# A change to a kernel

A Trainium2 kernel in raw Bass. Each change is traced through the code before it is run; then its result is given, and at the end why.

## The inputs

From the reference program:

~~~python
D_MODEL = 2048
BATCH = 1
SEQ = 256
DEPTH = 2
CHUNK = 64
Q_BLOCK = 128
FOX_HEAD_DIM = 128
FOX_HEADS = D_MODEL // (2 * FOX_HEAD_DIM)
FOX_WIDTH = FOX_HEADS * FOX_HEAD_DIM
CONV_CHANNELS = D_MODEL - FOX_WIDTH
CONV_WIDTH = 31
IN0_WIDTH = 3 * FOX_WIDTH + FOX_HEADS + 2 * CONV_CHANNELS
GDN_HEAD_DIM = 128
GDN_QK_HEADS = D_MODEL // GDN_HEAD_DIM
GDN_V_HEADS = 2 * GDN_QK_HEADS
GDN_QK_WIDTH = GDN_QK_HEADS * GDN_HEAD_DIM
GDN_V_WIDTH = GDN_V_HEADS * GDN_HEAD_DIM
GDN_QKV_WIDTH = 2 * GDN_QK_WIDTH + GDN_V_WIDTH
SHORT_CONV = 4
IN1_WIDTH = GDN_QKV_WIDTH + GDN_V_WIDTH + 2 * GDN_V_HEADS
D_FF = -(-8 * D_MODEL // (3 * 256)) * 256
N_EVEN = (DEPTH + 1) // 2
N_ODD = DEPTH // 2
NORM_EPS = 1e-6
kernel_name = "hybrid_fox_conformer_gdn_trunk"
~~~

The reference program's inputs, by name, type and shape:

~~~text
x: float32 [1, 256, 2048]
norm_mix0: float32 [1, 2048]
w_in0: float32 [1, 2048, 5128]
fgate_bias0: float32 [1, 8]
conv_w0: float32 [1, 31, 1024]
conv_b0: float32 [1, 1024]
conv_ln_g0: float32 [1, 1024]
conv_ln_b0: float32 [1, 1024]
w_out0: float32 [1, 2048, 2048]
norm_mix1: float32 [1, 2048]
w_in1: float32 [1, 2048, 12352]
short_conv1: float32 [1, 4, 8192]
a_log1: float32 [1, 32]
dt_bias1: float32 [1, 32]
o_norm1: float32 [1, 128]
w_out1: float32 [1, 4096, 2048]
norm_ffn: float32 [2, 2048]
w_gate: float32 [2, 2048, 5632]
w_up: float32 [2, 2048, 5632]
w_down: float32 [2, 5632, 2048]
final_norm: float32 [2048]
~~~

## The kernel

This version passes the check below. Parts that the changes do not touch are left out, as marked.

~~~python
import math
from contextlib import ExitStack
import concourse.bass as bass
from concourse import mybir
F32 = mybir.dt.float32
F32R = mybir.dt.float32r
BF16 = mybir.dt.bfloat16
ALU = mybir.AluOpType
ACT = mybir.ActivationFunctionType
AX = mybir.AxisListType
P = 128
T = 256
# ... lines 13 to 15 left out
GW = 512
GM = GW // P
# ... lines 18 to 20 left out
HEADS0 = 8
# ... lines 22 to 24 left out
GLU_COL = F_COL + HEADS0
# ... lines 26 to 29 left out
SV = V_HEADS // SETS
# ... lines 31 to 35 left out
class Group:
    def __init__(self, w, col, rhs, kind, kc=4, row=0, step=0, at=0, norm=None, k0=0):
        self.w, self.col, self.rhs, self.kind = w, col, rhs, kind
        self.kc, self.row, self.step, self.at, self.norm, self.k0 = kc, row, step, at, norm, k0
class Segment:
    def __init__(self, name, n, groups, deltanet=False, unrolled=False):
        self.name, self.n, self.groups, self.unrolled = name, n, groups, unrolled
        self.deltanet = deltanet
        self.scaled_of = [b for b, g in enumerate(groups) if g.kind not in ("resid", "fox2")]
        self.summed_of = [b for b, g in enumerate(groups) if g.kind != "fox2"]
        self.conv_of = [b for b, g in enumerate(groups) if g.kind[:5] in ("gdn_q", "gdn_k", "gdn_v")]
        self.silu_of = [b for b, g in enumerate(groups) if g.kind.startswith("gdn")]
# ... lines 48 to 51 left out
    def count(self, base, which):
        return base + len(which) * self.i + which.index(self.b)
    @property
    def scaled(self):
        return self.count(self.s.scaled, self.s.scaled_of)
    @property
    def summed(self):
        return self.count(self.s.summed, self.s.summed_of)
    @property
    def conv(self):
        return self.count(self.s.conv, self.s.conv_of)
    @property
    def silu(self):
        return self.count(self.s.silu, self.s.silu_of)
    @property
    def starts(self):
        return isinstance(self.i, int) and self.i == 0 and self.b == 0
def plan():
    def ffn(layer, norm):
        def gu(p, n):
            c = p * 2048
            return Segment(f"gu{p}", n, [
                Group(f"gate{layer}", c, "x", "gate", step=GW, norm=norm),
                Group(f"up{layer}", c, "x", "up", step=GW, at=p)])
        def down(p, final=None):
            kc = 4 if p < 2 else 3
            return Segment(f"down{p}", 4, [
                Group(f"down{layer}", 0, f"h{p % 2}", "resid", kc=kc, row=p * 2048, step=GW, norm=final, at=p)])
        return [gu(0, 4), gu(1, 4), down(0), gu(2, 3), down(1), down(2, norm + 1)]
    def z(j):
        return [Group("in1", 8192 + 1024 * j, "x", "gdn_z0", step=1024),
                Group("in1", 8192 + 1024 * j + GW, "x", "gdn_z1", step=1024)]
    def qkv(j):
        return [Group("in1", GW * j, "x", "gdn_q", step=GW, norm=2),
                Group("in1", 2048 + GW * j, "x", "gdn_k", step=GW),
                Group("in1", 4096 + 1024 * j, "x", "gdn_v0", step=1024),
                Group("in1", 4096 + 1024 * j + GW, "x", "gdn_v1", step=1024)]
# ... lines 89 to 96 stand in the diff
             Segment("in1_last", 1, z(SETS - 1) + [Group("out1", GW * n, "x", "resid", at=n) for n in range(4)],
                     deltanet=True),
             Segment("out1b", 4, [Group("out1", 0, "h0", "resid", row=2048, step=GW, norm=3)])]
    segs += ffn(1, 3)
    at = resid = pair = scaled = conv = silu = summed = 0
    for n, s in enumerate(segs):
        s.first, s.scaled, s.conv, s.silu = at, scaled, conv, silu
        at += s.n * len(s.groups)
        scaled += s.n * len(s.scaled_of)
        conv += s.n * len(s.conv_of)
        silu += s.n * len(s.silu_of)
        s.summed = summed
        summed += s.n * len(s.summed_of)
        s.next_kc = segs[n + 1].groups[0].kc if n + 1 < len(segs) else 0
        s.resid, s.pair = resid, pair
        resid += s.n * sum(g.kind == "resid" for g in s.groups)
        if s.groups[0].kind == "gate":
            pair += s.n
    return segs
def trunk(nc, x, norm_mix0, w_in0, fgate_bias0, conv_w0, conv_b0, conv_ln_g0, conv_ln_b0, w_out0,
          norm_mix1, w_in1, short_conv1, a_log1, dt_bias1, o_norm1, w_out1,
          norm_ffn, w_gate, w_up, w_down, final_norm, og_save, g_rows, l_diag, x_diag, out):
    weights = {"in0": w_in0[0], "out0": w_out0[0], "in1": w_in1[0], "out1": w_out1[0]}
    for layer in range(2):
        weights[f"gate{layer}"] = w_gate[layer]
        weights[f"up{layer}"] = w_up[layer]
        weights[f"down{layer}"] = w_down[layer]
    segs = plan()
    seg_of = {}
    for n, s in enumerate(segs):
        seg_of.setdefault(s.name, []).append(s)
    n_groups = sum(s.n * len(s.groups) for s in segs)
    ctx = ExitStack()
    with ctx:
        top = [0]
        def region(size):
            at = top[0]
# ... lines 134 to 143 left out
        raw = sb("raw", [P, NCH, 4, GW])
        w_hi = sb("w_hi", [P, 2, 4, GW], F32R)
        w_lo = sb("w_lo", [P, 2, 4, GW], F32R)
# ... lines 147 to 176 left out
        qT = sb("qT", [P, HEADS0, T], at=h1)
        kT = sb("kT", [P, HEADS0, T], at=h1 + 8192)
        v_tok = sb("v_tok", [P, HEADS0, TT, P], at=h1 + 16384)
        ncT = sb("ncT", [HEADS0, T], at=h1 + 24576)
        logf = sb("logf", [P, TT, HEADS0], at=h1 + 25600)
        cq = sb("cq", [P, TT, HEADS0], at=h1 + 25664)
# ... lines 183 to 212 left out
        I = sb("I", [P, SV, 3, P], at=h_at + 53248)
# ... lines 214 to 227 left out
        acc = ctx.enter_context(nc.psum_tensor("acc", [P, GM, GW], F32))
# ... lines 229 to 245 left out
        conv_start, conv_act, conv_added = sem("conv_start"), sem("conv_act"), sem("conv_added")
        ln_pe, ln_dve, ln_act = sem("ln_pe"), sem("ln_dve"), sem("ln_act")
        fx_scores, fx_turned, fx_out = sem("fx_scores"), sem("fx_turned"), sem("fx_out")
        fx_biased, fx_masked, fx_max, fx_exp = sem("fx_biased"), sem("fx_masked"), sem("fx_max"), sem("fx_exp")
        fx_recip, fx_normed, fx_copied = sem("fx_recip"), sem("fx_normed"), sem("fx_copied")
        fx_hi, fx_lo, ln_hi, ln_lo = sem("fx_hi"), sem("fx_lo"), sem("ln_hi"), sem("ln_lo")
# ... lines 252 to 265 left out
        def rhs_of(g):
            return {"x": xs, "h0": hs[0], "h1": hs[1]}[g.rhs][:, g.k0:]
        def walk(eng, visit, peel_first=True):
            before = None
            for s in segs:
                last = len(s.groups) - 1
                def round_(i, before, end):
                    for b in range(last + 1):
                        kc = s.next_kc if end and b == last else s.groups[(b + 1) % (last + 1)].kc
                        here = Place(s, i, b)
                        visit(here, before, kc)
                        before = here
                lo = int(peel_first or s.first == 0)
                hi = s.n if s.next_kc == s.groups[0].kc else s.n - 1
                if s.unrolled:
# ... lines 281 to 299 left out
        def resid_no(here):
            return here.s.resid + (here.g.at if here.s.name == "in1_last" else here.i)
# ... lines 302 to 316 left out
        def tick(steps, n=1):
            for _ in range(n):
                next(steps[0], None)
        def is_first(G):
            return isinstance(G, int) and G == 0
        def sync_program(sp_e):
            sp_e.dma_start(stage[:], x.rearrange("o (t p) d -> p (o t) d", p=P)).then_inc(x_in, 16)
            def load(here, before, kc):
                g, G = here.g, here.G
                w = weights[g.w]
                for c in range(NCH):
                    if not is_first(G):
                        sp_e.wait_ge(lo_ready, 8 * G + 2 * c - 6)
                    r0 = g.row + c * g.kc * P
                    col = bass.ds(g.col + g.step * here.i, GW)
                    sp_e.dma_start(raw[:, c, 0:g.kc], w[r0:r0 + g.kc * P, col].rearrange("(k p) n -> p k n", p=P))\
# ... lines 333 to 339 left out
        def pool_program(pool):
# ... lines 341 to 371 left out
            def post(here):
                s, i, g, G = here.s, here.i, here.g, here.G
                if g.kind == "resid":
                    R = resid_no(here)
                    for m in range(GM):
                        pool.wait_ge(acc_free, 4 * G + m + 1)
                        apart(pool)
                        row = resid_row(here, m)
                        nc.gpsimd.tensor_tensor(row, row, ut[:, m], ALU.add).then_inc(resid_added, 1)
                    if g.norm is not None:
                        for m in range(GM):
                            n = 16 * g.norm + 4 * i + m
                            pool.wait_ge(resid_added, 4 * R + m + 1)
                            pool.wait_ge(sq_added, n)
                            apart(pool)
                            row = resid_row(here, m)
                            nc.gpsimd.tensor_tensor(sq_one[:], row, row, ALU.mult).then_inc(sq_made, 1)
                            pool.wait_ge(sq_made, n + 1)
                            nc.gpsimd.tensor_tensor(sq_acc[:], sq_acc[:], sq_one[:], ALU.add).then_inc(sq_added, 1)
                if g.kind == "glu_gate":
                    pool.wait_ge(glu_sig, i + 1)
                    nc.gpsimd.tensor_tensor(u_pad[:, 4 * i:4 * i + 4, CONV_W - 1:], gt[:], ut[:],
                                            ALU.mult).then_inc(glu_made, 1)
                if g.kind == "up":
                    q = s.pair + i
                    pool.wait_ge(gate_silu, q + 1)
                    pool.wait_ge(scaled, here.scaled + 1)
                    nc.gpsimd.tensor_tensor(ut[:], gt[:], ut[:], ALU.mult).then_inc(h_prod, 1)
                    pool.wait_ge(h_prod, q + 1)
                    apart(pool)
                    hb = hs[g.at % 2]
                    hi = hb[:, bass.ds(4 * i, 4), 0, :]
                    nc.gpsimd.tensor_copy(hi, ut[:]).then_inc(h_hi, 1)
                    pool.wait_ge(h_hi, q + 1)
                    apart(pool)
                    nc.gpsimd.tensor_tensor(hb[:, bass.ds(4 * i, 4), 1, :], ut[:], hi.bitcast(F32),
                                            ALU.subtract).then_inc(h_ready, 1)
# ... lines 409 to 415 stand in the diff
                if here.starts and g.kind == "resid" and g.norm is not None:
# ... lines 417 to 423 stand in the diff
                if s.name == "in1_first" and b == 3:
                    pool.wait_ge(gg_act, 5)
                    pool.wait_ge(gg_dve, 4)
                    pool.dma_start(g_rows[0].rearrange("(h n) -> h n", n=3 * P), row_l[:].rearrange("h t c -> h (t c)"))\
                        .then_inc(rows_out, 16)
                    pool.dma_start(g_rows[1].rearrange("(h n) -> h n", n=3 * P), row_i[:].rearrange("h t c -> h (t c)"))\
                        .then_inc(rows_out, 16)
                    pool.wait_ge(rows_out, 32)
                if s.deltanet:
                    if b == 0:
                        steps[0] = gdn_pool(pool, set_of(here))
                    if s.name == "in1_last" and b == 2:
                        all_heads(pool, gd_pe, NP * (SETS - 1) + P_KQ)
                        pool.dma_start(qk_in[:].rearrange("p a b t -> p (a b) t"), og_rows(0)).then_inc(og_back, 16)
                    for c in range(NCH):
                        tick(steps, 6)
                        if s.name == "in1_last" and b == 2 and c == 0:
                            pool.wait_ge(og_ready, 2)
                            pool.dma_start(qk_in[:].rearrange("p a b t -> p (a b) t"), og_rows(1)).then_inc(og_back, 16)
                    if b == len(s.groups) - 1:
                        for _ in steps[0]:
                            pass
                        if s.name == "in1_last":
                            pool.dma_start(og_old[:], og_rows(2)).then_inc(og_back, 16)
            walk(pool, visit)
        def scalar_program(act):
            def split_hi(G, c, kc, h):
                if kc == 1 and h == 1:
                    return
                act.wait_ge(raw_in[c], 16 * G + 16)
                if not (isinstance(G, int) and G == 0 and c < 2):
                    if c == 1:
                        act.wait_ge(acc_ready, 4 * G)
                    else:
                        act.wait_ge(w_used, 3 * G + (c - 1 if c else 0))
                k = slice(0, min(2, kc)) if h == 0 else slice(2, kc)
                nc.scalar.activation(w_hi[:, c % 2, k], raw[:, c, k], ACT.Copy).then_inc(hi_ready, 2 if kc == 1 else 1)
# ... lines 461 to 473 left out
            def post(here):
# ... lines 475 to 481 left out
                if g.kind == "resid" and g.norm in (1, 2, 3):
                    n = 4 * g.norm + i
# ... lines 484 to 489 left out
                    dst = xs if c < 4 else hs[0]
                    a = 4 * (c % 2)
                    nc.scalar.activation(dst[:, k:k + 4, 0, :], src[:, a:a + 4], ACT.Copy).then_inc(og_hi, 1)
            rows = [(norm_mix0, G_MIX0, 16), (norm_mix1, G_MIX1, 16), (norm_ffn, G_FFN0, 32),
                    (final_norm, G_FINAL, 16), (conv_b0, CB, 8), (conv_ln_g0, LG, 8), (conv_ln_b0, LB, 8),
                    (o_norm1, ON, 1)]
            for src, r, n in rows:
                flat = src if len(src.shape) == 1 else src.rearrange("a b -> (a b)")
                act.dma_start(vrow[r:r + n, 0, :], flat.rearrange("(a b) -> a b", b=P)).then_inc(const_in, 16)
            cw = conv_w0[0].rearrange("w (c p) -> (w c) p", p=P)
            act.dma_start(vrow[0:124, 1, :], cw[0:124]).then_inc(const_in, 16)
            act.dma_start(vrow[0:124, 2, :], cw[124:248]).then_inc(const_in, 16)
            sw = short_conv1[0].rearrange("w (c p) -> (w c) p", p=P)
            act.dma_start(vrow[:, 3, :], sw[0:128]).then_inc(const_in, 16)
            act.dma_start(vrow[:, 4, :], sw[128:256]).then_inc(const_in, 16)
            act.dma_start(brow[:, 0:8], fgate_bias0).then_inc(const_in, 16)
            act.dma_start(brow[:, 8:40], a_log1).then_inc(const_in, 16)
            act.dma_start(brow[:, 40:72], dt_bias1).then_inc(const_in, 16)
            act.dma_start(wsm[:, :, 0:HEADS0], w_in0[0, :, F_COL:F_COL + HEADS0]
                           .rearrange("(k p) n -> p k n", p=P)).then_inc(wsm_in[0], 16)
            act.wait_ge(const_pe, 6)
            nc.scalar.activation(vec[:], aux[0][:, 0:NVEC], ACT.Copy).then_inc(const_cp, 1)
            nc.scalar.activation(conv_w[:].rearrange("p w c -> p (w c)"), aux[1][:, 0:248], ACT.Copy).then_inc(const_cp, 1)
            nc.scalar.activation(short_w[:].rearrange("p w c -> p (w c)"), aux[2][:, 0:256], ACT.Copy).then_inc(const_cp, 1)
            nc.scalar.activation(bias[:], aux[3][:, 0:72], ACT.Copy).then_inc(const_cp, 1)
            for k in range(0, KT, 2):
                act.wait_ge(x_trans, k // 2 + 1)
                for h in range(2):
                    nc.scalar.activation(xT[:, k + h], acc[:, (k // 2) % 4, h * T:(h + 1) * T], ACT.Copy)\
                        .then_inc(x_copied, 1)
            act.wait_ge(const_step, N_CONST)
            for c in range(4):
                act.wait_ge(xn_ready, c + 1)
                nc.scalar.activation(xs[:, 4 * c:4 * c + 4, 0, :], xn[:, c % 2], ACT.Copy).then_inc(xsh_ready, 1)
            split_hi(0, 0, 4, 0)
            split_hi(0, 0, 4, 1)
            steps = [iter(())]
            def visit(here, before, kc):
# ... lines 528 to 533 stand in the diff
                if s.name == "in1_last" and b == 2:
                    act.wait_ge(og_back, 16)
                    act.wait_ge(acc_ready, 4 * G)
                    og_upper(0, 2, qk_old)
                if s.name == "out1b" and here.starts:
                    all_heads(act, gd_dve, ND * SETS)
                    all_heads(act, gd_pe, NP * SETS)
                    act.wait_ge(og_back, 48)
                    og_upper(4, 2, og_old)
                    og_upper(6, 2, zs)
                for c in range(NCH):
                    def split(h):
                        if c < NCH - 1:
                            split_hi(G, c + 1, g.kc, h)
                        elif kc:
                            split_hi(G + 1, 0, kc, h)
                    split(0)
                    tick(steps, 2 if s.deltanet and c < NCH - 1 else 0)
                    if c < NCH - 1 or not s.deltanet:
                        split(1)
                    if c == 3 and before is not None and before.g.kind.startswith("gdn"):
                        silu_act(act, before)
                    if s.name == "in1_last" and b == 2 and c == 1:
                        act.wait_ge(og_back, 32)
                        og_upper(2, 2, qk_old)
                    if c == 0 and before is not None:
                        post(before)
                    if here.starts and c == 1 and g.norm is not None and g.kind != "resid" and s.name in NORMED:
                        norm_act(act, g.norm)
                    narrow_act(act, here, c)
                    if WOVEN(s, i, c):
                        tick(steps)
                    if s.name == "qkv" and c < NCH - 1:
                        conv_taps_act(act, *ADDS(12 * i + 4 * b + c))
                    if c < NCH - 1:
                        tick(steps, 4 if s.deltanet else WOVEN(s, i, c, 1))
                    else:
                        in_turn(steps, s.deltanet, lambda m: values(here, m) if g.kind == "fox2" else sums(G, m), split)
                        if s.name == "qkv":
                            conv_taps_act(act, *ADDS(12 * i + 4 * b + c))
                            tick(steps, WOVEN(s, i, c))
                if (s.deltanet and b == len(s.groups) - 1) or (s.name == "out0b" and here.starts):
                    for _ in steps[0]:
                        pass
# ... lines 578 to 584 left out
        def in_turn(steps, on, sum_, split):
            for n, m in enumerate((0, None, 1, None, 2, 3)):
                if on and n in (0, 1, 3, 4):
                    tick(steps)
                if m is not None:
                    sum_(m)
                if on and n in (2, 5):
                    tick(steps)
# ... lines 593 to 622 left out
        def narrow_act(act, here, c):
            n = here.G - here.s.first
            if here.s.name == "glu":
                if (n, c) == (0, 2):
                    small_act(act, 0, HEADS0)
# ... lines 628 to 646 left out
        def fox_gate_act(act):
            act.wait_ge(fox_pe0, 1)
            nc.scalar.activation(ncT[:], aux[1][0:HEADS0, 0:T], ACT.Copy, scale=-math.sqrt(P)).then_inc(fox_cp, 1)
# ... lines 650 to 729 left out
        def gdn_act(act, j):
# ... lines 731 to 745 left out
            for h in range(SV):
# ... lines 747 to 749 left out
                row = bass.ds(SV * j + h, 1)
                nc.scalar.activation(L[:, h, 0], L[:, h, 0], ACT.Exp, scale=-1.0, bias=gate_c[:, 0, row])
                last = nc.scalar.activation(L[:, h, 1:3], L[:, h, 1:3], ACT.Exp, scale=-1.0, bias=gate_c[:, 1, row])
                if h % 2:
                    last.then_inc(gd_act[h // 2], 1)
            for h in range(SV):
# ... lines 756 to 758 left out
                row = bass.ds(SV * j + h, 1)
                for n in range(3):
                    last = nc.scalar.activation(I[:, h, n], I[:, h, n], ACT.Exp, bias=gate_n[:, n, row])
# ... lines 762 to 803 left out
        def vector_program(dve):
            def split_lo(G, c, kc, h):
                if kc == 1 and h == 1:
                    return
                dve.wait_ge(hi_ready, 8 * G + 2 * c + (2 if kc == 1 else h + 1))
                k = slice(0, min(2, kc)) if h == 0 else slice(2, kc)
                nc.vector.tensor_tensor(w_lo[:, c % 2, k], raw[:, c, k], w_hi[:, c % 2, k].bitcast(F32),
                                        ALU.subtract).then_inc(lo_ready, 2 if kc == 1 else 1)
# ... lines 812 to 816 left out
            def room(here, before):
                s, i, b, kind = here.s, here.i, here.b, here.g.kind
                if kind == "resid":
# ... lines 820 to 828 left out
                elif kind == "up":
                    if not (isinstance(i, int) and i + s.pair == 0):
                        dve.wait_ge(h_ready, s.pair + i)
                    dve.wait_ge(resid_added, 4 * s.resid)
                elif kind == "glu_val" and i:
                    dve.wait_ge(glu_made, i)
                elif kind.startswith("gdn"):
                    dve.wait_ge(resid_added, 4 * s.resid)
# ... lines 837 to 853 left out
            def post(here):
# ... lines 855 to 857 left out
                if g.kind == "resid":
                    if g.norm in (1, 2, 3):
                        dve.wait_ge(resid_added, 4 * resid_no(here) + 4)
                        dve.wait_ge(xs_ready, 4 * g.norm + here.i)
                        gain_split(g.norm, here.i)
# ... lines 863 to 884 left out
                for m in range(2 * (q % 2), 2 * (q % 2) + 2):
                    w = short_w[:, 3 - s, bass.ds(ct + m, 1)]
                    if s == 0:
                        last = nc.vector.tensor_scalar(gt[:, m], ut[:, m], w, None, ALU.mult)
                    else:
                        last = nc.vector.scalar_tensor_tensor(gt[:, m, s:T], ut[:, m, 0:T - s], w, gt[:, m, s:T],
                                                              ALU.mult, ALU.add)
                last.then_inc(sc_step, 1)
            def long_conv(s, i, b, c):
                n = 4 * b + c
                if s.name == "glu" and i == 1:
                    conv_taps_dve(dve, *TAPS(n - 8))
                if s.name == "qkv":
                    n += 12 * i
                    conv_taps_dve(dve, *TAPS(n))
                    if n == 0:
                        conv_start_dve(dve)
                    if c < NCH - 1:
                        conv_adds_dve(dve, *ADDS(n))
            dve.wait_ge(const_step, N_CONST)
            dve.wait_ge(const_cp, 4)
            dve.wait_ge(x_copied, KT)
            for c in range(4):
                if c >= 2:
                    dve.wait_ge(xs_ready, c - 1)
                for k in range(4):
                    kt = 4 * c + k
                    last = nc.vector.tensor_scalar(xn[:, c % 2, k], xT[:, kt], vec[:, G_MIX0 + kt:G_MIX0 + kt + 1], None,
                                                   ALU.mult)
                last.then_inc(xn_ready, 1)
                if c >= 1:
                    first_lower(dve, c - 1)
            first_lower(dve, 3)
            split_lo(0, 0, 4, 0)
            split_lo(0, 0, 4, 1)
            steps = [iter(())]
            def visit(here, before, kc):
# ... lines 922 to 927 stand in the diff
                if s.name == "in1_last" and b == 2:
                    og_lower(0, 2, qk_old)
                if s.name == "out1b" and here.starts:
                    og_lower(4, 2, og_old)
                    og_lower(6, 2, zs)
                taps = before is not None and before.b in before.s.conv_of
                for c in range(NCH):
                    def split(h):
                        if c < NCH - 1:
                            split_lo(G, c + 1, g.kc, h)
                        elif kc:
                            split_lo(G + 1, 0, kc, h)
                    on = s.deltanet
                    tick(steps, 1 if on and c < NCH - 1 else 0)
                    split(0)
                    tick(steps, 1 if on and c < NCH - 1 else 0)
                    if c < NCH - 1 or not on:
                        split(1)
                    if s.name == "in1_last" and b == 2 and c == 1:
                        og_lower(2, 2, qk_old)
                    if c == 0 and before is not None:
                        post(before)
                    if here.starts and c == 1 and s.name in NORMED:
                        norm_dve(dve, g.norm)
                    narrow_dve(dve, here, c)
                    if WOVEN(s, i, c):
                        tick(steps)
                    if c < NCH - 1:
                        long_conv(s, i, b, c)
                        tick(steps, WOVEN(s, i, c, 1))
                    if c < NCH - 1:
                        for h in range(4):
                            q = 4 * c + h - 2
                            tick(steps, 1 if on else 0)
                            if taps and 0 <= q < 8:
                                conv_step_of(before, q)
                    else:
# ... lines 965 to 977 left out
                        if s.name == "qkv":
                            conv_adds_dve(dve, *ADDS(12 * i + 4 * b + c))
                            tick(steps, WOVEN(s, i, c))
                if (s.deltanet and b == len(s.groups) - 1) or (s.name == "out0b" and here.starts):
                    for _ in steps[0]:
                        pass
# ... lines 984 to 986 left out
            for m in range(GM):
                row = xT[:, 4 * i + m]
                dve.wait_ge(acc_free, 4 * here.G + m + 1)
                nc.vector.tensor_tensor(row, row, ut[:, m], ALU.add).then_inc(resid_added, 1)
            for m in range(GM):
                row, n = xT[:, 4 * i + m], 16 * 4 + 4 * i + m
                one = tmp[:, m % 2]
                dve.wait_ge(resid_added, 4 * R + m + 1)
                nc.vector.tensor_tensor(one, row, row, ALU.mult).then_inc(sq_made, 1)
# ... lines 996 to 1014 left out
        def narrow_dve(dve, here, c):
            n = here.G - here.s.first
            if here.s.name == "glu":
                if (n, c) == (0, 2):
                    small_lower(dve, 0, HEADS0)
                if (n, c) == (1, 1):
                    small_dve(dve, 0, HEADS0)
# ... lines 1022 to 1039 left out
        def fox_gate_dve(dve):
            z, az, e, u, ln, d, m, r = (t[:] for t in sp)
            w = TT * HEADS0
            ps = aux[3][:, 0:4 * HEADS0].rearrange("p (t two n) -> p t two n", t=TT, two=2)
            s0 = small[:, :, 0:HEADS0]
# ... lines 1045 to 1051 left out
            fb = bias[:, 0:HEADS0].unsqueeze(1).to_broadcast([P, TT, HEADS0])
# ... lines 1053 to 1057 left out
            nc.vector.tensor_tensor(s0, s0, rstd_c[:].unsqueeze(2).to_broadcast([P, TT, HEADS0]), ALU.mult).then_inc(fg_tmp, 1)
# ... lines 1059 to 1064 left out
        def softplus_steps(dve, link, z, az, e, u, ln, d, m, r, which, s0, _):
# ... lines 1066 to 1144 left out
        def fox_dve(dve):
            clock = [0]
            def biased(n):
                for p in range(2):
# ... lines 1149 to 1154 left out
                    last.then_inc(fx_biased, 1)
# ... lines 1156 to 1172 left out
            def low(n):
                for p in range(2):
                    h = 2 * n + p
                    dve.wait_ge(fx_hi, h + 1)
                    nc.vector.tensor_tensor(hs[0][:, h, 1, :], aux[2 * p + 1][:, 0:T], hs[0][:, h, 0, :].bitcast(F32),
                                            ALU.subtract).then_inc(fx_lo, 1)
            def ln_low(half):
                cs, hc = slice(4 * half, 4 * half + 4), slice(8 + 4 * half, 12 + 4 * half)
                dve.wait_ge(ln_hi, half + 1)
                nc.vector.tensor_tensor(hs[0][:, hc, 1, :], u_sq[:, cs], hs[0][:, hc, 0, :].bitcast(F32),
                                        ALU.subtract).then_inc(ln_lo, 1)
# ... lines 1184 to 1229 left out
        def gdn_dve(dve, j):
# ... lines 1231 to 1236 left out
            for a in range(SQ):
# ... lines 1238 to 1240 left out
                for b in range(2):
                    h = 2 * a + b
                    row = bass.ds(SV * j + h, 1)
                    nc.vector.scalar_tensor_tensor(L[:, h, 0], aux[a][:, 0:P], gate_b[:, 0, row], L[:, h, 0],
                                                   ALU.mult, ALU.mult)
                    last = nc.vector.scalar_tensor_tensor(L[:, h, 1:3].rearrange("p n c -> p (n c)"), aux[a][:, P:3 * P],
                                                          gate_b[:, 1, row], L[:, h, 1:3].rearrange("p n c -> p (n c)"),
# ... lines 1248 to 1459 left out
        def fox_pool(pool):
            for h in range(HEADS0):
                pool.wait_ge(fx_biased, h + 1)
# ... lines 1463 to 1465 left out
        def tensor_program(pe):
# ... lines 1467 to 1484 left out
            def norm(n):
                pe.wait_ge(sq_added, 16 * n + 16)
                mm(aux[0][:, 0:T], ones[:], sq_acc[:], start=True, stop=True)
                for t in range(TT):
                    last = mm(aux[0][:, T + t:T + t + 1], sq_acc[:, t * P:(t + 1) * P], ones[:, 0:1], start=True, stop=True)
                last.then_inc(ss_ready, 1)
            def narrow(which, n):
                pe.wait_ge(wsm_lo, which + 1)
                for t in range(TT):
                    o = aux[3][:, 2 * n * t:2 * n * (t + 1)]
                    for k in range(KT):
                        fr = slice(t * P, (t + 1) * P)
                        mm(o, xs[:, k, 0, fr], wsm_s[:, k, 0:2 * n], start=k == 0, stop=k == KT - 1,
                           skip_group_check=True)
                        last = mm(o[:, 0:n], xs[:, k, 1, fr], wsm_s[:, k, 0:n], start=False, stop=k == KT - 1,
                                  skip_group_check=True)
                last.then_inc(wsm_mm, 1)
            pe.wait_ge(const_step, N_CONST)
            pe.wait_ge(const_cp, 4)
            steps = [iter(())]
            def values(here, c):
                G = here.G
                for low, tokens in V_QUARTER if c < NCH - 1 else V_LAST:
                    if low:
                        pe.wait_ge(lo_ready, 8 * G + 2 * c + 2)
                    w = w_lo if low else w_hi
                    for t, k, h in ((t, k, h) for t in tokens for k in range(4) for h in range(1 if low else 2)):
                        kk = 4 * c + k
                        if kk == 0 and h == 0 and not low:
                            pe.wait_ge(acc_free, 4 * G + 2 * t - 3)
                        last = mm(acc[:, 2 * t, :], xs[:, kk, h, t * P:(t + 1) * P], w[:, c % 2, k, :],
                                  start=kk == 0 and not low and h == 0, stop=low and kk == KT - 1, skip_group_check=True)
                        if low and k == 3:
                            if c == NCH - 1:
                                last.then_inc(acc_ready, 2)
                            elif t == TT - 1:
                                last.then_inc(w_used, 1)
            def visit(here, before, kc_):
                s, i, b, g, G = here.s, here.i, here.b, here.g, here.G
# ... lines 1524 to 1529 stand in the diff
                    pe.wait_ge(hi_ready, 8 * G + 2 * c + 2)
                    if s.name in NORMED and here.starts:
                        pe.wait_ge(xs_ready, 4 * g.norm + c + 1)
                    if s.name == "in1_last" and b == 2:
                        pe.wait_ge(og_ready, c + 1)
                    if s.name == "out1b":
# ... lines 1536 to 1547 stand in the diff
                            tick(steps)
                        continue
                    for low, rows in QUARTER if c < NCH - 1 else LAST_QUARTER:
                        if low:
                            pe.wait_ge(lo_ready, 8 * G + 2 * c + 2)
                        for n, (m, k) in enumerate((m, k) for m in rows for k in range(g.kc)):
                            if c == 0 and not low and k == 0:
                                if is_first(G):
                                    pe.wait_ge(x_copied, KT)
                                else:
                                    pe.wait_ge(acc_free, 4 * G + m - 3)
                            kk = g.kc * c + k
                            end = kk == NCH * g.kc - 1
                            cols = slice(m * P, (m + 1) * P)
                            if low:
                                last = mm(acc[:, m, T:2 * T], w_lo[:, c % 2, k, cols], r[:, kk, 0], start=False,
                                          stop=end, skip_group_check=True)
                                if c == NCH - 1 and k == g.kc - 1:
                                    last.then_inc(acc_ready, 1)
                                elif c < NCH - 1 and (m, k) == (GM - 1, g.kc - 1):
                                    last.then_inc(w_used, 1)
                            else:
                                mm(acc[:, m, :], w_hi[:, c % 2, k, cols], r[:, kk], start=kk == 0, stop=end,
                                   skip_group_check=True)
                            if s.deltanet and n % 8 in ((7,) if low else (3, 7)):
                                tick(steps)
                    if s.name in NORMED and here.starts and c == 1:
# ... lines 1575 to 1585 stand in the diff
                if s.name == "glu" and n == 1:
                    pe.wait_ge(fox_lf, 1)
                    for t in range(TT):
                        o = aux[2][:, 8 * t:8 * t + 8]
                        for q in range(t + 1):
                            w = triu if q == t else ones
                            mm(o, w[:], logf[:, q], start=q == 0, stop=q == t)
                    for t in range(TT):
                        o2 = aux[1][0:HEADS0, t * P:(t + 1) * P]
                        for q in range(t + 1):
                            w = triu if q == t else ones
                            last = mm(o2, logf[:, q], w[:], start=q == 0, stop=q == t)
                    last.then_inc(fox_pe0, 1)
                if s.name == "in1_first" and n == 0:
                    narrow(1, 64)
                if s.name == "in1_first" and n == 1:
                    pe.wait_ge(gg_dve, 2)
                    for t in range(TT):
                        mm(aux[1][:, 32 * t:32 * t + 32], triu[:], gate_g[:, t], start=True, stop=True)
                    mm(aux[2][:, 0:V_HEADS], ones[:], gate_g[:, 0], start=True, stop=True).then_inc(gg_pe, 1)
                    for t in range(TT):
                        mm(aux[3][0:V_HEADS, t * P:(t + 1) * P], gate_g[:, t], triu[:], start=True, stop=True)
                    mm(aux[3][0:V_HEADS, 2 * P:2 * P + 1], gate_g[:, 0], ones[:, 0:1], start=True, stop=True)\
                        .then_inc(gg_pe, 1)
                if s.deltanet and b == len(s.groups) - 1:
                    for _ in steps[0]:
                        pass
            walk(pe, visit)
            norm(4)
            for k in range(KT // 2):
                pe.wait_ge(y_made, k // 2 + 1)
                if k >= 2:
                    pe.wait_ge(y_out, 2 * k - 2)
                for t in range(TT):
                    for h in range(2):
# ... lines 1621 to 1627 stand in the diff
            def scores(n):
                pe.wait_ge(scaled, qkv.scaled + (2 if n < 2 else 4))
                pe.wait_ge(fox_cp, 2)
                for p in range(2):
                    h = 2 * n + p
                    sel = ident[0:HEADS0, h:h + 1].to_broadcast([HEADS0, P])
                    for t in range(TT):
                        o = aux[2 * p][:, P * t:P * t + P * (t + 1)]
                        mm(o, qT[:, h, t * P:(t + 1) * P], kT[:, h, 0:P * (t + 1)], start=True, stop=False)
                        last = mm(o, sel, ncT[:, 0:P * (t + 1)], start=False, stop=True)
                    last.then_inc(fx_scores, 1)
            def turn(n):
                for p in range(2):
                    B = aux[2 * p + 1]
                    pe.wait_ge(fx_normed, 2 * n + p + 1)
                    if n:
                        pe.wait_ge(fx_lo, 2 * n + p - 1)
                    tr(B[:, 0:P], sc[:, p, 0, 0:P], ident[:])
                    for q in range(TT):
                        last = tr(B[:, P * (q + 1):P * (q + 2)], sc[:, p, 1, q * P:(q + 1) * P], ident[:])
                    last.then_inc(fx_turned, 1)
            def outputs(n):
                pe.wait_ge(acc_free, 4 * (qkv.first + (3 if n < 2 else 6)))
                for p in range(2):
                    B, h = aux[2 * p + 1], 2 * n + p
                    pe.wait_ge(fx_copied, h + 1)
                    mm(B[:, 0:T], v_tok[:, h, 0], pT[:, p, 0:T], start=True, stop=False, skip_group_check=True)
                    mm(B[:, P:T], v_tok[:, h, 1], pT[:, p, T:T + P], start=False, stop=True, skip_group_check=True)\
                        .then_inc(fx_out, 1)
            def ln_sums(src, first):
                for t in range(TT):
                    for c in range(CT):
                        last = mm(aux[2 * t + first][:, 384:512], ones[:], src[:, c, t * P:(t + 1) * P],
                                  start=c == 0, stop=c == CT - 1)
                last.then_inc(ln_pe, 1)
            scores(0)
            yield from upto(clock, 3)
            turn(0)
            scores(1)
            yield from upto(clock, 4)
            outputs(0)
            yield from upto(clock, 6)
            turn(1)
            yield from upto(clock, 7)
            outputs(1)
            yield from upto(clock, 8)
            scores(2)
            yield from upto(clock, 11)
            turn(2)
            scores(3)
            yield from upto(clock, 12)
            pe.wait_ge(conv_step, CONV_W * CONV_DVE)
            pe.wait_ge(conv_added, CONV_W - 1)
            ln_sums(conv, 0)
            outputs(2)
            yield from upto(clock, 13)
            turn(3)
            yield from upto(clock, 14)
            outputs(3)
            pe.wait_ge(ln_act, 1)
            ln_sums(u_sq, 1)
        def gdn_pe(pe, mm, tr, j):
            clock = [0]
            def fr(t):
                return slice(t * P, (t + 1) * P)
            yield from upto(clock, 4)
            pe.wait_ge(l2_act, 7 * j + 1)
            for n in range(4):
                last = mm(aux[n][:], ones[:], qk_sq[:, n // 2, 2 * (n % 2):2 * (n % 2) + 2, :], start=True, stop=True)
                if n == 1:
                    yield from upto(clock, 5)
            last.then_inc(l2_pe, 1)
            for a in range(SQ):
                yield from upto(clock, 18 + 2 * a)
                pe.wait_ge(l2_dve, 2 * j + 2)
                k = qk_in[:, 1, a]
                mm(aux[a][:, 0:P], k[:, fr(0)], k[:, fr(0)], start=True, stop=True)
                mm(aux[a][:, P:3 * P], k[:, fr(1)], k, start=True, stop=True).then_inc(gd_pe[a], 1)
                if a >= 2:
                    scores(pe, mm, j, a - 2)
            for a in range(2, SQ):
                yield from upto(clock, 22 + 2 * a)
                scores(pe, mm, j, a)
            for a in range(SQ):
                yield from upto(clock, 32 + 3 * a)
                pe.wait_ge(gd_dve[a], ND * j + D_I)
                for b in range(2):
                    last = tr(aux[a][:, fr(b)], L[:, 2 * a + b, 1], ident[:])
                last.then_inc(gd_pe[a], 1)
            for a in range(SQ):
                yield from upto(clock, 46 + a)
                pe.wait_ge(gd_act[a], NA * j + A_LT)
                pe.wait_ge(conv_silu, 6 * j + 4)
# ... lines 1721 to 1797 left out
        def _(eng):
            sync_program(eng)
        @block.gpsimd
        def _(eng):
            pool_program(eng)
        @block.scalar
        def _(eng):
            scalar_program(eng)
        @block.vector
        def _(eng):
            vector_program(eng)
        @block.tensor
        def _(eng):
# ... lines 1811 to 1824 left out
def WOVEN(s, i, c, late=0):
    if s.name == "qkv":
        return int(i == 1)
    return int((s.name == "out0a" and c == 1 + late) or (s.name == "out0b" and isinstance(i, int) and i == 0 and c == 0))
# ... lines 1829 to 1868 left out
~~~

## The check

Each version is built for the chip and then run in the instruction-level simulator with its race detector on. The run must end, and the outputs must be finite and agree with the reference within bounds. A version can fail by a data race, a semaphore race, a deadlock, NaN or inf, wrong values, a read of memory that it has not written, or a refusal by the build. The simulator fills memory that was never written with NaN and refuses most reads of bytes that still belong to an earlier tile.

## Change 1, to the kernel above

~~~diff
--- before.py
+++ after.py
@@ -89,8 +89,7 @@
     segs = [Segment("glu", 2, [Group("in0", GLU_COL, "x", "glu_val", step=GW, norm=0),
                                Group("in0", GLU_COL + 1024, "x", "glu_gate", step=GW)]),
             Segment("qkv", 2, [Group("in0", 1024 * n, "x", f"fox{n}", step=GW) for n in range(3)]),
-            Segment("out0a", 4, [Group("out0", 0, "h0", "resid", kc=1, step=GW)], unrolled=True),
-            Segment("out0b", 4, [Group("out0", 0, "h0", "resid", kc=3, row=4 * P, step=GW, norm=1, k0=4)])]
+            Segment("out0b", 4, [Group("out0", 0, "h0", "resid", step=GW, norm=1)])]
     segs += ffn(0, 1)
     segs += [Segment("in1_first", 1, qkv(0)),
              Segment("in1", SETS - 1, z(0) + qkv(1), deltanet=True),
@@ -409,7 +408,7 @@
             steps = [iter(())]
             def visit(here, before, kc):
                 s, i, b, g = here.s, here.i, here.b, here.g
-                if s.name == "out0a" and here.starts:
+                if s.name == "out0b" and here.starts:
                     fox_pool(pool)
                 if before is not None:
                     post(before)
@@ -417,7 +416,7 @@
                     pool.wait_ge(ss_ready, g.norm)
                     pool.memset(sq_acc[:], 0.0).then_inc(sq_zeroed, 1)
                     pool.wait_ge(sq_zeroed, g.norm)
-                if s.name == "down2" and s.resid < 20 and here.starts:
+                if s.name == "down2" and s.resid < 16 and here.starts:
                     pool.wait_ge(acc_ready, 4 * s.first)
                     pool.dma_start(wsm[:], w_in1[0, :, BA_COL:BA_COL + 64]
                                    .rearrange("(k p) n -> p k n", p=P)).then_inc(wsm_in[1], 16)
@@ -528,6 +527,8 @@
                 s, i, b, g, G = here.s, here.i, here.b, here.g, here.G
                 if s.name == "qkv" and i == 1 and b == 0:
                     steps[0] = fox_act(act)
+                if s.name == "out0b" and here.starts:
+                    tick(steps, 8)
                 if s.deltanet and b == 0:
                     steps[0] = gdn_act(act, set_of(here))
                 qk_old = qk_in[:].rearrange("p a b t -> p (a b) t")
@@ -922,6 +923,8 @@
                 s, i, b, g, G = here.s, here.i, here.b, here.g, here.G
                 if s.name == "qkv" and i == 1 and b == 0:
                     steps[0] = fox_dve(dve)
+                if s.name == "out0b" and here.starts:
+                    tick(steps, 8)
                 if s.deltanet and b == 0:
                     steps[0] = gdn_dve(dve, set_of(here))
                 qk_old = qk_in[:].rearrange("p a b t -> p (a b) t")
@@ -1524,6 +1527,9 @@
                 r = rhs_of(g)
                 if s.name == "qkv" and i == 1 and b == 0:
                     steps[0] = fox_pe(pe, mm, tr)
+                if s.name == "out0b" and here.starts:
+                    for _ in steps[0]:
+                        pass
                 if s.deltanet and b == 0:
                     steps[0] = gdn_pe(pe, mm, tr, set_of(here))
                 for c in range(NCH):
@@ -1536,12 +1542,10 @@
                         pe.wait_ge(og_ready, 4 + c + 1)
                     if s.name.startswith("down"):
                         pe.wait_ge(h_ready, DOWN_NEEDS(s, g))
-                    if s.name == "out0a":
-                        pe.wait_ge(fx_lo, c + 1)
-                    if s.name == "out0b" and c < 3:
-                        pe.wait_ge(fx_lo, (7, 8, 8)[c])
-                        if c:
-                            pe.wait_ge(ln_lo, c)
+                    if s.name == "out0b" and c < 2:
+                        pe.wait_ge(fx_lo, 4 * c + 4)
+                    if s.name == "out0b" and c > 1:
+                        pe.wait_ge(ln_lo, c - 1)
                     if g.kind == "fox2":
                         values(here, c)
                         if WOVEN(s, i, c):
@@ -1575,11 +1579,6 @@
                         norm(g.norm)
                     if s.name == "qkv" and WOVEN(s, i, c):
                         tick(steps)
-                if s.name == "out0a":
-                    tick(steps)
-                if s.name == "out0b" and here.starts:
-                    for _ in steps[0]:
-                        pass
                 n = G - s.first
                 if s.name == "glu" and n == 0:
                     narrow(0, HEADS0)
@@ -1621,7 +1620,7 @@
                         last = tr(aux[(2 * k + t) % 4][:, h * P:(h + 1) * P], xT[:, 2 * k + h, t * P:(t + 1) * P], ident[:])
                 last.then_inc(y_pe, 1)
         def DOWN_NEEDS(s, g):
-            layer_pairs = 0 if s.resid < 20 else 11
+            layer_pairs = 0 if s.resid < 16 else 11
             return layer_pairs + min(11, 4 * (g.at + 1))
         def fox_pe(pe, mm, tr):
             clock, qkv = [0], seg_of["qkv"][0]
~~~

### Trace

1. The hunks in order.
- plan: `out0a` (4 groups, kc=1) is dropped and `out0b` becomes 4 groups with kc=4, row 0, k0 0. Group numbers `G`, `s.resid`, `s.summed` and `next_kc` of `qkv` shift.
- Pool: `fox_pool` moves to the start of `out0b`; touches `fx_biased` and the order against `post(before)`.
- Pool: the `down2` threshold goes from 20 to 16.
- ScalarE and VectorE: `tick(steps, 8)` is added at the start of `out0b`.
- TensorE: the drain of `fox_pe` moves to the head of the first `out0b` visit.
- TensorE: new `fx_lo` and `ln_lo` waits per chunk; the old tick and drain are removed.
- `DOWN_NEEDS`: threshold 20 to 16.

2. The resid counts. Before: `out0a` 0, `out0b` 4, layer-0 `down0` 8, `down1` 12, `down2` 16, `in1_last` 20, `out1b` 24, layer-1 downs 28, 32, 36. After: `out0b` 0, downs 4, 8, 12, `in1_last` 16, `out1b` 20, downs 24, 28, 32. With `s.resid < 16`, layer 0 gives 4, 8, 12 (true) and layer 1 gives 24, 28, 32 (false). Both thresholds still separate the layers.

3. The operand indices. `kk = g.kc * c + k` with kc=4 runs 0..15 over `hs[0]`, and weight rows are `c * 4 * P`. Chunk 0 reads heads 0..3 and waits `fx_lo` 4; chunk 1 reads heads 4..7 and waits 8. `low` increments once per head in order, so both are right. Chunk 2 reads slots 8..11 and waits `ln_lo` 1; chunk 3 reads 12..15 and waits 2, matching `hc = slice(8 + 4 * half, 12 + 4 * half)`. The high halves are covered by `dve.wait_ge(fx_hi, h + 1)` and `dve.wait_ge(ln_hi, half + 1)`.

4. Group numbering. `glu` holds G=0..3, `qkv` G=4..9, so `out0b` starts at G=10, where `out0a` used to start. `fox_pool` therefore runs at the same place in the Pool stream. The last `qkv` group is `fox2` at G=9, its `values` bring `acc_free` to 4*9+4 = 40.

5. The generator clock. In `qkv` round i=1, `WOVEN` returns 1 for every chunk, and each engine ticks once per chunk on TensorE: 3 groups times 4 chunks, 12 ticks. On ScalarE `if WOVEN(s, i, c): tick(steps)` fires each chunk, then `tick(steps, ... WOVEN(s, i, c, 1))` for c<3 and another tick in the `qkv` branch for c=3, so up to two per chunk. The body of `upto`, `fox_act` and the schedule of `fox_dve` are left out, so their clock values cannot be counted. On TensorE the old version gave 12 ticks in `qkv`, four more in `out0a`, then a drain.

6. What TensorE now runs at the head of G=10, before any `out0b` matmul. With 12 ticks `fox_pe` has stopped at about `upto(clock, 12)`. The drain issues `ln_sums(conv, 0)` after `conv_step` and `conv_added`, then `outputs(2)` waiting `acc_free` at `4 * (qkv.first + 6)` = 40 and `fx_copied` 5, 6, then `turn(3)` waiting `fx_normed` 7, 8 and `fx_lo` 5, 6, then `outputs(3)`, then `ln_act` 1 and `ln_sums(u_sq, 1)`. Is any of these produced only after something TensorE issues in G=10? `acc_free` 40 comes from `values(here, m)` in the visit of G=9.

7. Can ScalarE reach those steps without TensorE progress in G=10? In the old order ScalarE had, in each of four `out0a` groups, a tick at c==1 and a late tick at c==2: 8 ticks. Then in `out0b` at c==0 came two more (`WOVEN` ignores `late` there) and the final drain. The new `tick(steps, 8)` reproduces the 8 at once. What follows is c=0: `split_hi(10, 1, 4, 0)` waits `raw_in[1]` and `acc_ready` at 4*10 = 40, given by G=9; `post(before)`; two ticks. At c=1, `split_hi(10, 2, ...)` waits `w_used` at 3*10+1 = 31, which TensorE increments only after chunk 0 of G=10. So TensorE's drain, and `fx_lo` 4, must be satisfiable with 8+2 ticks on ScalarE.

8. Is that enough? In the old order TensorE drained `fox_pe` after all four chunks of the first `out0b` group, but c=0 waited `fx_lo` 7, c=1 `fx_lo` 8 and `ln_lo` 1. `fx_lo` 7 needs `outputs(3)`, so `outputs(3)` was issued within the four `out0a` ticks (clocks 12 to 15); there is no yield after clock 14, so `ln_act` 1 and `ln_sums(u_sq, 1)` were issued there too. All TensorE fox work thus completed before chunk 0 of old `out0b`. ScalarE then had at most 8 ticks plus the two at c==0 before its c=1 split blocked on `w_used`. The new budget is identical, so the drain is satisfiable.

9. The later chunks. New chunk 1 needs `fx_lo` 8, which old chunk 1 also needed. New chunk 2 needs `ln_lo` 1, old chunk 1 needed it; new chunk 3 needs `ln_lo` 2, old chunk 2 needed it. Between c=0 and the end-of-visit drain neither engine ticks, so the old code had all of these from the 8+2 ticks, since the drain stands behind splits that wait on `w_used` 32 and 33-equivalents. No requirement grows. VectorE mirrors this: `split_lo(10, 1, ...)` waits `hi_ready` 83, 84, from ScalarE's c=0 split, which follows ScalarE's 8 ticks.

10. Do the 8 ticks now overtake `post(before)` for G=9? In the old order the first `out0a` tick came at c==1, after `post(before)` at c==0. Now ticks come first on ScalarE and VectorE. The printed parts of `post` handle `resid`; `fox2` is excluded from `scaled_of` and `summed_of`, and its values are copied in the G=9 visit itself. The remaining lines of `post` are left out. On Pool the order of `fox_pool` and `post` is unchanged.

11. Cross waits inside the ticks. ScalarE's 8 ticks wait on VectorE fox steps and the reverse; each has its 8 at the same point, with nothing from G=10 in front. Pool's `fox_pool` waits `fx_biased` up to 8, given within those steps as before, when Pool was likewise blocked there. If a ScalarE step among the 8 needed VectorE's tick 9, which follows `split_lo` waiting on ScalarE's later split, a cycle would form; in the old order VectorE's tick 9 stood behind `hi_ready` from ScalarE's split after its tick 8 as well, so no such need exists.

12. Removed waits. The `out0a` accumulation, `ut` use and `resid_added` counts follow `s.resid`, now 0: `R` = 0..3. The `room` lines for `resid` are left out; they served R=0 in `out0a` before. `out0b` has `next_kc` 4 equal to its kc, so it rolls as a loop with the first trip peeled; `isinstance(i, int) and i == 0` still holds there. `Pool` zeroes `sq_acc` after `ss_ready` 1 as before. PSUM: fox work uses `aux`, the matmuls use `acc`, and the first `acc` write waits `acc_free` at `4 * G + m - 3` = 37..40.

13. Weighing. No index, count or wait printed disagrees. The riskiest new access is the TensorE read of `hs[0]` slots 0..15 in G=10, closed by `pe.wait_ge(fx_lo, 4 * c + 4)` and `pe.wait_ge(ln_lo, c - 1)`. The main residual risk is a deadlock or race hidden in left-out fox steps. The forecast is that the version passes.

Verdict before the run: it passes the check (chance of passing: 80 in 100).

### Result

The version failed with a data race.

~~~text
PsumBankConflict: PSUM bank conflict (core 0): PE WRITE(aux0) and the earlier DVE READ(aux0) both use PSUM bank 4, partitions 0-31, and nothing orders them: the earlier instruction is DVE instruction #370 and engine PE is only synchronized with DVE instructions through #368.
Prior Instruction I-8513 : DVE TensorScalarPtr out=[dt.float32@sc_97_set+256:[[1024, 128], [1, 256]]] in=[dt.float32@aux0_set+128:[[512, 128], [1, 256]], 0.08838834764831843, dt.float32@cq_81_set+14:[[16, 128], [1, 1]]] op0=AluOpType.mult reverse0=False op1=AluOpType.add reverse1=False apply_transpose=False is_tensor_scalar_addr=False is_scalar_tensor_tensor=False is_tensor_tensor_scan=False negate_second_output=False  update:S[fx_biased]++1
Current Instruction I-14954 :  PE Matmult wait:S[conv_added]>=30 out=[dt.float32@aux0_set+384:[[512, 128], [1, 128]]] in=[dt.float32@conv_96_set:[[2048, 128], [1, 128]], dt.float32@ones_65_set:[[128, 128], [1, 128]]] start_tensor_calc=True stop_tensor_calc=False tile_size=(128, 128) tile_position=(0, 0) 
~~~

## Trying a fix

The message sets TensorE's write of `aux0` columns 384 to 511, the first matmul of `ln_sums(conv, 0)`, against VectorE instruction 370, a read of the same bank. Its `cq` offset 14 is 8 * 1 + 6: token tile 1 of head 6, so `biased(3)`, p=0. TensorE is ordered only through 368. Before the change, the thirteenth tick of `fox_pe` followed the first `out0a` group, whose `lo_ready` waits likely covered that read. The change's `for _ in steps[0]:` at the head of `out0b` issues the sums right after `scores(3)`, and neither `conv_step` nor `conv_added` counts the read. The repair must wait for both heads of `biased(3)`, since the sums write `aux[0]` and `aux[2]`: `fx_biased` 8. Placed beside the sums it keeps the early drain. The other printed fox writes have `fx_normed`, `fx_copied` or `fx_lo` in front; `ln_sums(u_sq, 1)` keeps its `ln_act` wait.

~~~diff
--- before.py
+++ after.py
@@ -1678,4 +1678,5 @@
             pe.wait_ge(conv_step, CONV_W * CONV_DVE)
             pe.wait_ge(conv_added, CONV_W - 1)
+            pe.wait_ge(fx_biased, 8)
             ln_sums(conv, 0)
             outputs(2)
~~~

`fx_biased` rises once per head, so 8 orders both score banks before the sums. `scores(3)` is already issued, and the message shows head 6 read before `outputs(2)` exists, so the read needs nothing behind the new wait; head 7 is the next pass of the same loop. The remaining risk is a second fault in left-out fox or normalization steps that relied on the old interleaving. The later waits appear sufficient, so a pass is likely. Chance of passing: 83 in 100.

The patched version passed the check.

The run confirms that a wait for `fx_biased` 8 ahead of the sums closes the race and does not deadlock; the patched version was not run on a chip. It cures the fault and keeps the early drain. "The other printed fox writes have `fx_normed`, `fx_copied` or `fx_lo` in front" is too wide: `scores(0)` waits for `scaled` and `fox_cp`. What `lo_ready` covered before was a guess.

## Why change 1 failed

The deciding rule is in the Trainium skill, "PSUM — Partial Sum Buffer": two engines that access one bank and quadrant at the same time collide, even on disjoint columns. `scores(3)` fills columns 0:384 and `ln_sums` columns 384:512, so separate columns gave no protection.

In the passing kernel the tick that issued the sums came after a whole `out0a` group, whose `pe.wait_ge(lo_ready, 8 * G + 2 * c + 2)` likely covered the reads; the body of `upto` and the `fox_dve` schedule are left out. A chip would be harmed whenever the two accesses overlap in time, with status 1004 and wrong scores read; this was not run.

The trace in hindsight. Step 6 listed the right instruction, "`ln_sums(conv, 0)` after `conv_step` and `conv_added`", but asked only whether the waits could be met. Steps 7 to 9 and 11 stayed on deadlock. Step 12 then closed PSUM with "fox work uses `aux`, the matmuls use `acc`", which assumes that nothing conflicts inside `aux`.

No step asked what the removed `out0a` groups had ordered for the instructions ticked behind them. Step 13 therefore weighed the `hs[0]` read as the riskiest access. The recounted numbers hold: resid 4, 8, 12 against 24, 28, 32, G=10, `acc_free` 40, `w_used` 31 and `hi_ready` 83, 84. The patched version bears out the deadlock reasoning as far as the check goes: the early drain completes even with one more wait in it.

To carry over. When woven TensorE steps are moved ahead of the waits of the loop they were interleaved with, list each moved PSUM write by bank and quadrant and find what orders it after the last access there by another engine: a wait on that access itself, or on something ordered after it. Disjoint columns do not close the question, and neither does showing that the waits can be met.
